# A change to a kernel

A Trainium2 kernel in raw Bass. Each change is traced through the code before it is run; then its result is given, and at the end why.

## The inputs

From the reference program:

~~~python
D_MODEL = 1024
BATCH = 1
SEQ = 256
DEPTH = 2
CHUNK = 64
N_A_LAYERS = DEPTH // 2
N_B_LAYERS = DEPTH - N_A_LAYERS
M_HEADS = 4
M_QK_DIM = D_MODEL // (2 * M_HEADS)
M_V_DIM = D_MODEL // M_HEADS
M_QK_WIDTH = M_HEADS * M_QK_DIM
M_V_WIDTH = M_HEADS * M_V_DIM
M_IN_WIDTH = 2 * M_QK_WIDTH + 2 * M_V_WIDTH + 2 * M_HEADS
GATE_SOFTCAP = 15.0
MH_NORM_EPS = 1e-6
A_HEADS = 16
A_KV_HEADS = 4
A_HEAD_DIM = D_MODEL // A_HEADS
A_GROUP = A_HEADS // A_KV_HEADS
A_KV_WIDTH = A_KV_HEADS * A_HEAD_DIM
WINDOW = 128
WINDOW_CHUNKS = WINDOW // CHUNK
ROPE_THETA = 10000.0
N_EXPERTS = 16
N_GROUPS = 4
EXPERTS_PER_GROUP = N_EXPERTS // N_GROUPS
TOP_K = 2
D_FF_EXPERT = D_MODEL // 2
DN_ALPHA = (2.0 * DEPTH) ** 0.25
DN_BETA = (8.0 * DEPTH) ** -0.25
LN_EPS = 1e-5
kernel_name = 'yoco_mlstm_swa_sink_grouped_moe_deepnorm'
~~~

The reference program's inputs, by name, type and shape:

~~~text
x: float32 [1, 256, 1024]
w_in_a: float32 [1, 1024, 3080]
b_gates_a: float32 [1, 8]
mh_norm_a: float32 [1, 1024]
w_out_a: float32 [1, 1024, 1024]
w_kv_shared: float32 [1024, 512]
w_q_b: float32 [1, 1024, 1024]
sinks_b: float32 [1, 16]
w_out_b: float32 [1, 1024, 1024]
w_router: float32 [1024, 16]
b_router: float32 [16]
w_gu: float32 [2, 16, 1024, 1024]
w_down: float32 [2, 16, 512, 1024]
ln_g: float32 [2, 2, 1024]
ln_b: float32 [2, 2, 1024]
~~~

## The kernel

This version passes the check below. Parts that the changes do not touch are left out, as marked.

~~~python
import concourse.bass as bass
from concourse import mybir
from contextlib import ExitStack
F32 = mybir.dt.float32
I32 = mybir.dt.int32
ACT = mybir.ActivationFunctionType
ALU = mybir.AluOpType
AX_X = mybir.AxisListType.X
SEQ, D = 256, 1024
P = 128
NT = SEQ // P
KC = D // P
HALF = 512
# ... lines 14 to 16 left out
A_HEADS, A_KV, DH, CHUNK = 16, 4, 64, 64
PAIRS = A_HEADS // 2
KV_W = A_KV * DH
EXPERTS, GROUPS, FF = 16, 4, 512
# ... lines 21 to 25 left out
START = 2
U = 4
TURNS = EXPERTS // U
ALPHA = 4.0 ** 0.25
CAP = 15.0
LN_EPS, MH_EPS = 1e-5, 1e-6
LOW = -1.0e30
NG, ND = 4, 2
G_MIX = [0, 20]
# ... lines 35 to 37 left out
def build(nc, x, w_in_a, b_gates_a, mh_norm_a, w_out_a, w_kv_shared, w_q_b, sinks_b, w_out_b,
          w_router, b_router, w_gu, w_down, ln_g, ln_b, rope, out):
    ctx = ExitStack()
    with ctx:
        def sb(name, shape, dt=F32):
            return ctx.enter_context(nc.sbuf_tensor(name, shape, dt))
        def sem(name):
            return ctx.enter_context(nc.semaphore(name))
        big = [sb(f"big{n}", [P, KC, D]) for n in range(NG)]
        small = [sb(f"small{n}", [P, FC, D]) for n in range(ND)]
        ident = sb("ident", [P, P])
# ... lines 49 to 56 left out
        hT = sb("hT", [P, KC, SEQ])
        bufA = sb("bufA", [P, 2048])
        bufB = sb("bufB", [P, 2048])
        bufC = sb("bufC", [P, 1536])
# ... lines 61 to 67 stand in the diff
        w_gate = v_shift[:, :, :].rearrange("p t n -> p (t n)")[:, 0:KC * GW].rearrange("p (k n) -> p k n", k=KC)
        qkT = bufA[:, :].rearrange("p (g n) -> p g n", g=8)
        gate_o = bufA[:, :].rearrange("p (t n) -> p t n", t=NT)
        val = bufB[:, :].rearrange("p (t n) -> p t n", t=NT)
        wts = bufC[:, :].rearrange("p (h n) -> p h n", h=M_HEADS)
        lane = [bufC[0:M_HEADS, n * SEQ:(n + 1) * SEQ] for n in range(6)]
# ... lines 74 to 80 stand in the diff
        probT = [bufA[:, 1024 + n * 512:1024 + (n + 1) * 512] for n in range(2)]
        res = gate_o
        xe = [bufB[:, 0:1024].rearrange("p (k s) -> p k s", k=KC),
              hT[:, 4:8, :].rearrange("p k n -> p (k n)").rearrange("p (k s) -> p k s", k=KC)]
# ... lines 85 to 89 left out
        heT = bufC[:, 1280:1536]
        spill_w = hT[:, 0:4, :].rearrange("p k n -> p (k n)")
        r_logit = st[:, 0:32]
        r_prob = st[:, 32:64].rearrange("p (t e) -> p t e", t=NT)
# ... lines 94 to 99 stand in the diff
        oh = ro[:, 2, :].rearrange("p (t e) -> p t e", t=NT)
        pos = sb("pos", [P, EXPERTS, NT])
        gate = sb("gate", [P, EXPERTS, NT])
        extra_f = sb("extra_f", [P, 4])
        extra = sb("extra", [P, 1], I32)
        ln = st[:, 0:40].rearrange("p (t n) -> p t n", t=NT)
        pb = [ctx.enter_context(nc.psum_tensor(f"pb{n}", [P, HALF], F32)) for n in range(8)]
        big_in = [[sem(f"big_in{n}_{q}") for q in range(4)] for n in range(NG)]
        small_in = [[sem(f"small_in{n}_{q}") for q in range(2)] for n in range(ND)]
        x_in = [sem(f"x_in{t}") for t in range(NT)]
        gates_w_in, params_in = sem("gates_w_in"), sem("params_in")
        gate_zero = sem("gate_zero")
        consts = sem("consts")
        turned = sem("turned")
        hT_dve, hT_act = sem("hT_dve"), sem("hT_act")
        qk_done, qk_sb = sem("qk_done"), sem("qk_sb")
        gates_done, gates_read = sem("gates_done"), sem("gates_read")
        v_done, v_sb = sem("v_done"), sem("v_sb")
        lanes_ready = sem("lanes_ready")
        small_T, small_sb = sem("small_T"), sem("small_sb")
        m_bcast, s_done = sem("m_bcast"), sem("s_done")
        w_arg, w_exp, w_masked, p_ready = sem("w_arg"), sem("w_exp"), sem("w_masked"), sem("p_ready")
        o_done, o_sb, mh_bcast = sem("o_done"), sem("o_sb"), sem("mh_bcast")
        den_done, den_inv = sem("den_done"), sem("den_inv")
        num_done, sq_done, hn_ready = sem("num_done"), sem("sq_done"), sem("hn_ready")
# ... lines 125 to 130 stand in the diff
        x_got, x_sb = sem("x_got"), sem("x_sb")
        gu_done, silu_done, he_ready = sem("gu_done"), sem("silu_done"), sem("he_ready")
        heT_done, heT_sb, back_sb = sem("heT_done"), sem("heT_sb"), sem("back_sb")
        mh_used, num_sb, std_ready, rms_in, rms_std, gated = (
            sem("mh_used"), sem("num_sb"), sem("std_ready"), sem("rms_in"), sem("rms_std"), sem("gated"))
        inv_ready = sem("inv_ready")
# ... lines 137 to 143 stand in the diff
        sc_done, mx_ready, e_done, es_done, pn_ready, pT_done, pT_sb, pv_done, outT_sb = (
            sem("sc_done"), sem("mx_ready"), sem("e_done"), sem("es_done"), sem("pn_ready"), sem("pT_done"),
            sem("pT_sb"), sem("pv_done"), sem("outT_sb"))
        shift_zero = sem("shift_zero")
        dch, ach = sem("dch"), sem("ach")
        stored = sem("stored")
# ... lines 150 to 154 left out
        SCB = [[[0, 1], [4, 5]], [[2, 3], [6, 7]]]
        SC_ORDER = [(t, par, jj) for t in range(NT) for jj in range(2) for par in range(2)]
        @block.sync
        def _(sp):
            def load_big(n, src):
                buf, sems, _ = big_at(n)
                v = src.rearrange("(k p) n -> p k n", p=P)
                for q in range(4):
                    sp.dma_start(buf[:, 2 * q:2 * q + 2, :], v[:, 2 * q:2 * q + 2, :]).then_inc(sems[q], 16)
            def load_small(n, src):
                buf, sems, _ = small_at(n)
                v = src.rearrange("(k p) n -> p k n", p=P)
                for q in range(2):
                    sp.dma_start(buf[:, 2 * q:2 * q + 2, :], v[:, 2 * q:2 * q + 2, :]).then_inc(sems[q], 16)
            for t in range(NT):
                sp.dma_start(h[:, t, :], x[0, t * P:(t + 1) * P, :]).then_inc(x_in[t], 16)
# ... lines 171 to 178 left out
            for l in range(2):
# ... lines 180 to 185 left out
                if l == 0:
                    load_dn(0)
                    load_dn(1)
                    sp.wait_ge(qk_done, 8)
                    load_gu(0)
                    sp.wait_ge(v_done, 4)
                    load_gu(1)
                    sp.wait_ge(o_done, 4)
                    load_gu(2)
                    sp.wait_ge(mix_done, 4)
                    load_gu(3)
                else:
                    sp.wait_ge(y_done, DONE - 1)
# ... lines 199 to 201 left out
                    for q in range(2):
                        sp.dma_start(bv[:, 4 * q:4 * q + 4, :], v[:, 4 * q:4 * q + 4, :]).then_inc(sems[q], 16)
                    sp.wait_ge(gu_done, DONE)
# ... lines 205 to 208 left out
                    sp.wait_ge(y_done, DONE)
                    load_dn(0)
                    sp.wait_ge(q_done, 4)
                    load_gu(2)
                    sp.wait_ge(qT_done, 4)
                    load_dn(1)
                    sp.wait_ge(mix_done, 12)
                    load_gu(3)
                def next_gu(e, i=0):
                    sp.wait_ge(gu_done, i * U + (DONE + e - 3))
                    load_gu(i * U + e, e)
                def next_dn(e, i=0):
                    sp.wait_ge(y_done, i * U + (DONE + e - 1))
# ... lines 222 to 234 left out
                for e in range(e + 1, EXPERTS):
                    next_dn(e)
                s = ov[l]
# ... lines 238 to 244 stand in the diff
                            for k in range(KC + FC):
                                sp.wait_ge(s["w_used"], n0 + (k + START))
                                src = (w_gu[l, bass.ds(e, 1), k * P:(k + 1) * P, :] if k < KC else
# ... lines 248 to 256 stand in the diff
            nc.gpsimd.memset(ident[:, :], 0.0).then_inc(consts, 1)
            nc.gpsimd.memset(zero[:, :], 0.0).then_inc(consts, 1)
            pool.wait_ge(consts, 3)
            nc.gpsimd.affine_select(out=ident[:, :], in_=ident[:, :], compare_op=ALU.not_equal, fill=1.0, base=0,
# ... lines 261 to 272 left out
            for hd in range(M_HEADS):
                pool.wait_ge(w_exp, hd + 1)
                for blk in range(2):
                    d = wts[:, hd, 256 * blk:256 * blk + P]
                    nc.gpsimd.tensor_tensor(d, d, tri[:, :], ALU.mult).then_inc(w_masked, 1)
            for n in range(8):
# ... lines 279 to 281 left out
                nc.gpsimd.tensor_tensor(p3, p3, st[:, o + 16:o + 20].rearrange("p (s o) -> p s o", o=1).to_broadcast([P, 4, P]),
                                        ALU.mult).then_inc(pn_ready, 1)
        NCONST = 7 + (USED < SLOTS)
        @block.tensor
        def _(pe):
            mm = nc.tensor.matmul
# ... lines 288 to 290 left out
            def turn(src, n, t, j, bank0):
                for kk in range(4):
                    k = 4 * j + kk
# ... lines 294 to 299 stand in the diff
            def project(n, t, c, bank, done):
                w = big_at(n)[0]
                for k in range(KC):
                    if t == 0 and c == 0 and k % 2 == 0:
                        wait_big(n, k // 2)
                    last = mm(pb[bank][:, :], hT[:, k, t * P:(t + 1) * P], w[:, k, c * HALF:(c + 1) * HALF],
                              start=k == 0, stop=k == KC - 1)
                last.then_inc(done, 1)
# ... lines 308 to 361 left out
            for t in range(NT):
                for hd in range(M_HEADS):
                    c = t * M_HEADS + hd
                    for s in range(t + 1):
                        lo = (s + t) * P
                        last = mm(pb[7][:, c:c + 1], wts[:, hd, lo:lo + P], ones[:, 0:1], start=s == 0, stop=s == t)
            last.then_inc(den_done, 1)
            for hd in range(M_HEADS):
                for t in range(NT):
                    for s in range(t + 1):
                        lo = (s + t) * P
# ... lines 373 to 379 stand in the diff
                last = bcast_row(bank, 8, c)
            last.then_inc(mh_bcast, 1)
            pe.wait_ge(w_arg, 2 * M_HEADS)
            project(2, 1, 0, 5, o_done)
# ... lines 384 to 389 left out
            for c in range(2):
                project(3, 0, c, c, mix_done)
            pe.wait_ge(gated, 2)
            for j in range(2):
# ... lines 394 to 412 stand in the diff
                       skip_group_check=True)
                pe.wait_ge(chosen, l + 1)
                mm(pb[1][:, 0:16], tri[:, :], oh[:, 0, :], start=True, stop=True)
                mm(pb[1][:, 16:32], ones[:, 0:1].to_broadcast([P, P]), oh[:, 0, :], start=True, stop=False)
# ... lines 417 to 430 stand in the diff
                            last.then_inc(x_got, 1)
                def gate_up(u, i, E0, P0):
                    n = G_EXP[l] + u
                    w = big_at(n)[0]
                    pe.wait_ge(he_ready, E0 + u)
                    for k in range(KC):
                        if k % 2 == 0:
                            wait_big(n, k // 2, i)
                        if u % 2 == 0 and k % 4 == 0:
                            pe.wait_ge(x_sb, (P0 + u // 2) * 2 + (k // 4 + 1 - START))
# ... lines 441 to 446 left out
                def inner_T(u, E0, P0):
                    pe.wait_ge(he_ready, E0 + (u + 1))
                    pe.wait_ge(heT_sb, E0 + u)
                    if u % 2:
                        pe.wait_ge(pickg_ready, P0 + (u // 2 + 1))
                    else:
                        pe.wait_ge(back_sb, P0 + u // 2)
# ... lines 454 to 477 left out
                def scatter(m, E0, P0, last_one):
                    pe.wait_ge(y_sb, (E0 + 2 * m) * 2 + (4 - START))
                    pe.wait_ge(back_sb, P0 + (m + 1))
                    for t in range(NT):
                        for c in range(2):
                            ins = mm(pb[4 + 2 * t + c][:, :], back[:, t * P:(t + 1) * P],
                                     ye[:, c * HALF:(c + 1) * HALF], start=False, stop=last_one,
                                     skip_group_check=True)
                            if last_one:
                                ins.then_inc(mix_done, 1)
                def one_turn(i, first, final):
                    E0 = EXPERTS * l + i * U + START
                    P0 = PAIRS_E * l + i * 2 + START
                    for m in range(2):
# ... lines 492 to 506 left out
                        elif not (final and m == 0):
                            gather(m + 2, P0, range(4))
                        down(b, i, E0)
                        if over:
                            pe.wait_ge(back_sb, P0 + (m + 1))
# ... lines 512 to 518 stand in the diff
                with pe.Fori(1, TURNS - 1) as i:
                    one_turn(i, False, False)
                one_turn(TURNS - 1, False, True)
                overflow(l)
                bcast_row(2, 4 + 2 * l + 1, 1).then_inc(ln_rows, 1)
            def overflow(l):
# ... lines 525 to 531 stand in the diff
                            pe.wait_ge(s["pick"], n + 1)
                            for half in range(2):
                                if half:
# ... lines 535 to 542 left out
                            for k in range(KC):
                                pe.wait_ge(s["w_in"], (n * (KC + FC) + (k + 1)) * 16)
# ... lines 545 to 559 left out
                            for kk in range(FC):
                                pe.wait_ge(s["w_in"], (n * (KC + FC) + (KC + kk + 1)) * 16)
                                hf, jj = kk // 2, kk % 2
# ... lines 563 to 575 left out
                    bcast_row(0, 2 * l + 1, 1)
                    bcast_row(3, 4 + 2 * l + 1, 0)
            def big_zero(b):
# ... lines 579 to 587 stand in the diff
                wait_hT(3, t)
                for k in range(KC):
                    if t == 0 and k % 4 == 0:
# ... lines 591 to 596 left out
            for g in range(A_KV):
                for t in range(NT):
                    c = (g % 2) * SEQ + t * P
                    last = nc.tensor.transpose(pb[4 + g // 2][:, c:c + P],
                                               kdup[:, t, g, :, :].rearrange("p d n -> p (d n)"), ident[:, :])
                if g % 2:
                    last.then_inc(kT_done, 1)
            def turn_q(t):
# ... lines 605 to 631 stand in the diff
                    t, par, jj = SC_ORDER[n]
                    pe.wait_ge(pn_ready, n + 1)
                    for s in range(4):
# ... lines 635 to 652 stand in the diff
            project(G_MIX[1], 1, 0, 2, q_done)
            attend(0)
            project(G_MIX[1], 1, 1, 3, q_done)
# ... lines 656 to 658 left out
            wo = G_MIX[1] + 1
            pe.wait_ge(outT_sb, 2)
            project(wo, 0, 0, 0, mix_done)
            attend(4)
            project(wo, 0, 1, 1, mix_done)
# ... lines 664 to 671 stand in the diff
            A = nc.scalar.activation
            n_ach = [0]
            def link(ins):
                n_ach[0] += 1
                ins.then_inc(ach, 1)
                act.wait_ge(ach, n_ach[0])
# ... lines 678 to 685 left out
            def take_hT(n, t, bank0):
                act.wait_ge(turned, 4 * n + 2 * t + 2)
                A(hT[:, 4:8, t * P:(t + 1) * P], pb[bank0 + 2 * t + 1][:, :].rearrange("p (k n) -> p k n", k=4),
                  ACT.Copy).then_inc(hT_act, 1)
            def ln_std_part(n, t):
                act.wait_ge(ln_std_in, NT * n + t + 1)
                A(ln[:, t, 15:16], ln[:, t, 14:15], ACT.Sqrt).then_inc(ln_std, 1)
            for t in range(NT):
                take_hT(0, t, 4)
            act.dma_start(rows[0:4, :], ln_g.rearrange("l w n -> (l w) n")).then_inc(params_in, 16)
            act.dma_start(rows[4:8, :], ln_b.rearrange("l w n -> (l w) n")).then_inc(params_in, 16)
# ... lines 697 to 703 stand in the diff
                act.wait_ge(qk_done, 2 * (g // 2) + 2)
                A(qkT[:, g, :], pb[g // 2][:, (g % 2) * SEQ:(g % 2 + 1) * SEQ], ACT.Copy,
# ... lines 706 to 708 left out
            A(tanh_rows, pb[4][0:GW, 0:SEQ], ACT.Tanh, bias=b_gate[:, 0:1], scale=1.0 / CAP).then_inc(gates_read, 1)
            act.wait_ge(gates_read, 1)
            link(A(lane[2], tanh_rows[32:GW, :], ACT.Exp, scale=-CAP))
            A(lane[2], lane[2], ACT.Ln, bias=ones[0:M_HEADS, 0:1]).then_inc(a2d, 1)
            for n, bank in enumerate((5, 6, 7, 4)):
                act.wait_ge(v_done, n + 1)
                A(val[:, n // 2, (n % 2) * HALF:(n % 2 + 1) * HALF], pb[bank][:, :], ACT.Copy).then_inc(v_sb, 1)
            act.wait_ge(d2a, 2)
            A(st[:, 8:16], st[:, 8:16], ACT.Exp).then_inc(a2d, 1)
            for hd in range(M_HEADS):
                act.wait_ge(w_arg, 2 * hd + 2)
                A(wts[:, hd, :], wts[:, hd, :], ACT.Exp).then_inc(w_exp, 1)
            def o_gate(n, bank):
                act.wait_ge(o_done, n + 1)
                A(gate_o[:, n // 2, (n % 2) * HALF:(n % 2 + 1) * HALF], pb[bank][:, :], ACT.Sigmoid).then_inc(o_sb, 1)
# ... lines 724 to 727 left out
            for hd in range(M_HEADS):
                act.wait_ge(num_done, hd + 1)
                for t in range(NT):
                    c = t * M_HEADS + hd
                    A(wts[:, hd, t * P:t * P + M_V], pb[hd][:, t * M_V:(t + 1) * M_V], ACT.Square,
                      scale=st[:, 16 + c:17 + c], accum_out=st[:, 24 + c:25 + c]).then_inc(sq_done, 1)
                    act.wait_ge(sq_done, hd * 2 + t + 1)
            act.wait_ge(rms_in, 1)
            A(st[:, 32:40], st[:, 32:40], ACT.Sqrt).then_inc(rms_std, 1)
            act.wait_ge(std_ready, 1)
            for t in range(NT):
                for hd in range(M_HEADS):
                    c = 40 + t * M_HEADS + hd
                    A(val[:, t, hd * M_V:(hd + 1) * M_V], pb[hd][:, t * M_V:(t + 1) * M_V], ACT.Copy,
                      scale=st[:, c:c + 1]).then_inc(num_sb, 1)
            o_gate(2, 5)
# ... lines 744 to 759 stand in the diff
                    act.wait_ge(y_done, E0 + (u + 1))
                    A(ye[p:p + 64, HALF:2 * HALF], pb[2][64:128, :], ACT.Copy).then_inc(y_sb, 1)
                def silu(u, E0):
                    act.wait_ge(gu_done, E0 + (u + 1))
                    A(act_g[u % 2], pb[0][:, 0:256], ACT.Silu).then_inc(silu_done, 1)
                def one_turn(i, final):
                    E0 = EXPERTS * l + i * U + START
                    P0 = EXPERTS // 2 * l + i * 2 + START
                    for m in range(2):
# ... lines 769 to 771 left out
                        if not over:
                            take_x(m + 1, P0, 1)
                            silu(2 * m + 2, E0)
                            if not final:
                                take_x(m + 2, P0, 0)
# ... lines 777 to 783 stand in the diff
                    one_turn(i, False)
                one_turn(TURNS - 1, True)
                s = ov[l]
                rounds = act.value_load(extra[0:1, 0:1], min_val=0, max_val=3)
                with act.If(rounds > 0):
                    with act.Fori(0, rounds) as j:
                        with act.Fori(0, EXPERTS) as e:
                            n = j * EXPERTS + e
                            for half in range(2):
                                act.wait_ge(s["x"], n * 2 + (half + 1))
                                A(xe[0][:, 4 * half:4 * half + 4, :].rearrange("p k s -> p (k s)"), pb[1][:, :], ACT.Copy
                                  ).then_inc(s["xs"], 1)
                            act.wait_ge(s["w_used"], n * (KC + FC) + (KC + START))
                            A(act_g[0], pb[0][:, 0:256], ACT.Silu).then_inc(s["silu"], 1)
# ... lines 798 to 803 left out
            for t in range(NT):
# ... lines 805 to 808 left out
                A(v_shift[64:128, t, :], pb[t][0:64, KV_W:2 * KV_W], ACT.Copy).then_inc(v_split, 1)
            for b in range(2):
                act.wait_ge(kT_done, b + 1)
                A(kT[:, 2 * b:2 * b + 2, :].rearrange("p g n -> p (g n)"), pb[4 + b][:, :], ACT.Copy).then_inc(kT_sb, 1)
# ... lines 813 to 820 stand in the diff
                act.wait_ge(mx_ready, n + 1)
                if n >= 2:
# ... lines 823 to 828 left out
                A(st[:, o + 8:o + 12], st[:, o + 8:o + 12], ACT.Exp).then_inc(e_done, 1)
            take_qT(0)
            for n in range(4):
                exps(n)
# ... lines 833 to 840 stand in the diff
            V = nc.vector
            n_dch = [0]
            def link(ins):
                n_dch[0] += 1
                ins.then_inc(dch, 1)
                dve.wait_ge(dch, n_dch[0])
            def take_hT(n, t, bank0):
                dve.wait_ge(turned, 4 * n + 2 * t + 1)
                V.tensor_copy(hT[:, 0:4, t * P:(t + 1) * P], pb[bank0 + 2 * t][:, :].rearrange("p (k n) -> p k n", k=4)
                              ).then_inc(hT_dve, 1)
            def ln_sum(n, t, src, bank0):
# ... lines 852 to 864 stand in the diff
                for c in range(2):
                    cc = slice(c * HALF, (c + 1) * HALF)
                    V.scalar_tensor_tensor(out=src[:, t, cc], in0=src[:, t, cc], scalar=ln[:, t, 12:13],
                                           in1=pb[g_banks[c]][:, :], op0=ALU.subtract, op1=ALU.mult)
                dve.wait_ge(ln_std, NT * n + t + 1)
# ... lines 870 to 878 stand in the diff
                take_hT(0, t, 4)
            dve.wait_ge(gates_w_in, 64)
            V.tensor_scalar(b_gate[:, :], b_gate[:, :], 1.0 / CAP, None, ALU.mult).then_inc(d2a, 1)
# ... lines 882 to 887 left out
            V.tensor_tensor(lane[5], lane[1], lane[2], ALU.subtract).then_inc(lanes_ready, 1)
            dve.wait_ge(small_T, 1)
            link(V.tensor_copy(st[:, 0:8], pb[4][:, 0:8]))
            V.tensor_scalar(st[:, 8:16], pb[4][:, 8:16], 88.0, None, ALU.min).then_inc(d2a, 1)
# ... lines 892 to 894 left out
            for hd in range(M_HEADS):
                mb = pb[5 + hd // 2][:, (hd % 2) * SEQ:(hd % 2 + 1) * SEQ]
                V.tensor_scalar(wts[:, hd, 0:SEQ], mb, st[:, hd:hd + 1], 0.0, ALU.add, ALU.min).then_inc(w_arg, 1)
                V.tensor_scalar(wts[:, hd, SEQ:SEQ + P], mb[:, P:SEQ], st[:, 4 + hd:5 + hd], 0.0, ALU.add, ALU.min
                                ).then_inc(w_arg, 1)
            for hd in range(M_HEADS):
                dve.wait_ge(s_done, hd + 1)
                dve.wait_ge(w_masked, 2 * hd + 2)
                V.tensor_tensor(wts[:, hd, :], wts[:, hd, :], pb[hd][:, 0:SEQ + P], ALU.mult).then_inc(p_ready, 1)
# ... lines 904 to 909 left out
            V.reciprocal(st[:, 16:24], st[:, 40:48]).then_inc(den_inv, 1)
            dve.wait_ge(sq_done, 8)
            V.tensor_scalar(st[:, 32:40], st[:, 24:32], 1.0 / M_V, MH_EPS, ALU.mult, ALU.add).then_inc(rms_in, 1)
            dve.wait_ge(rms_std, 1)
            link(V.reciprocal(st[:, 40:48], st[:, 32:40]))
            V.tensor_tensor(st[:, 40:48], st[:, 40:48], st[:, 16:24], ALU.mult).then_inc(std_ready, 1)
            dve.wait_ge(mh_bcast, 1)
            for t in range(NT):
                for c, bank in ((0, 7), (1, 4)):
                    cc = slice(c * HALF, (c + 1) * HALF)
                    dve.wait_ge(o_sb, 2 * t + c + 1)
                    dve.wait_ge(num_sb, M_HEADS * (t + 1))
                    link(V.tensor_tensor(gate_o[:, t, cc], gate_o[:, t, cc], pb[bank][:, :], ALU.mult))
                    ins = V.tensor_tensor(val[:, t, cc], val[:, t, cc], gate_o[:, t, cc], ALU.mult)
                ins.then_inc(gated, 1)
                take_hT(1, t, 0)
# ... lines 926 to 939 stand in the diff
                link(V.reciprocal(r_s[:, 4:6], r_s[:, 2:4]))
                link(V.tensor_tensor(r_prob, lg, b3(r_s[:, 4:6], 16), ALU.mult))
                link(V.tensor_tensor(r_sel, r_prob, b_rt[:, :].rearrange("p (o e) -> p o e", o=1).to_broadcast([P, NT, 16]), ALU.add))
                s4 = st[:, 64:96].rearrange("p (q a b) -> p q a b", a=2, b=2)
                hi = r_logit[:, 0:16].rearrange("p (q a) -> p q a", a=2)
                lo = r_logit[:, 16:32].rearrange("p (q a) -> p q a", a=2)
# ... lines 946 to 969 left out
                V.tensor_tensor(oh, oh1, oh2, ALU.add).then_inc(chosen, 1)
# ... lines 971 to 980 left out
            def count_rounds(l):
# ... lines 982 to 985 left out
                V.tensor_copy(extra[:, :], extra_f[:, 1:2]).then_inc(lists, 1)
# ... lines 987 to 993 left out
            def experts(l):
                def one_turn(i, final):
                    E0 = EXPERTS * l + i * U + START
                    P0 = EXPERTS // 2 * l + i * 2 + START
                    for m in range(2):
# ... lines 999 to 1001 left out
                        if not final:
                            dve.wait_ge(x_got, (P0 + m) * 2 + (2 - START))
                            dve.wait_ge(pickg_ready, P0 + (m + 1))
# ... lines 1005 to 1012 left out
                def times_up(u, E0):
                    dve.wait_ge(silu_done, E0 + (u + 1))
                    V.tensor_tensor(act_g[u % 2], act_g[u % 2], pb[0][:, 256:512], ALU.mult).then_inc(he_ready, 1)
# ... lines 1016 to 1020 left out
                def take_y(u, E0):
                    p = (u % 2) * 64
                    dve.wait_ge(y_done, E0 + (u + 1))
                    V.tensor_copy(ye[p:p + 64, 0:HALF], pb[2][0:64, :]).then_inc(y_sb, 1)
# ... lines 1025 to 1038 left out
            def overflow(l):
                s = ov[l]
                rounds = dve.value_load(extra[0:1, 0:1], min_val=0, max_val=3)
                with dve.If(rounds > 0):
                    with dve.Fori(0, rounds) as j:
                        V.tensor_scalar(pos[:, :, :], pos[:, :, :], float(USED), None, ALU.subtract).then_inc(s["dve"], 1)
                        with dve.Fori(0, EXPERTS) as e:
# ... lines 1046 to 1051 left out
                            V.tensor_tensor(act_g[0], act_g[0], pb[0][:, 256:512], ALU.mult).then_inc(s["he"], 1)
# ... lines 1053 to 1055 left out
                            dve.wait_ge(s["w_used"], n * (KC + FC) + (KC + FC + START))
                            V.tensor_copy(ye[0:64, 0:HALF], pb[2][0:64, :])
                            V.tensor_copy(ye[0:64, HALF:2 * HALF], pb[2][64:128, :]).then_inc(s["ys"], 1)
                            dve.wait_ge(s["z"], n + 1)
                            dve.wait_ge(s["zs"], n * 4 + START)
                            for t in range(NT):
                                for c in range(2):
                                    cc = slice(c * HALF, (c + 1) * HALF)
# ... lines 1064 to 1073 stand in the diff
                    ln_sum(2 * l + 1, t, res, 4)
                overflow(l)
                for t in range(NT):
# ... lines 1077 to 1100 left out
                       ).then_inc(q_rotd, 1)
            inv = float(DH) ** -0.5
            def soft_in(n):
# ... lines 1104 to 1118 stand in the diff
                link(V.tensor_tensor(st[:, o:o + 4], st[:, o + 8:o + 12], st[:, o + 12:o + 16], ALU.add))
                V.reciprocal(st[:, o + 16:o + 20], st[:, o:o + 4]).then_inc(inv_ready, 1)
            def soft_T(n):
                t, par, jj = SC_ORDER[n]
                dve.wait_ge(pT_done, n + 1)
# ... lines 1124 to 1130 stand in the diff
                rotate_q(0, c)
            for n0 in (0, 4):
                for n in range(n0, n0 + 4):
                    soft_in(n)
                for nn in (n0, n0 + 2):
# ... lines 1136 to 1139 left out
                    if n0 == 0:
                        rotate_q(1, nn // 2)
                    take_out(nn + 1)
# ... lines 1143 to 1148 stand in the diff
def kernel(**inputs):
    import numpy as _np
    import concourse.bacc as _bacc
# ... lines 1152 to 1168 left out
~~~

## The check

Each version is built for the chip and then run in the instruction-level simulator with its race detector on. The run must end, and the outputs must be finite and agree with the reference within bounds. A version can fail by a data race, a semaphore race, a deadlock, NaN or inf, wrong values, a read of memory that it has not written, or a refusal by the build. The simulator fills memory that was never written with NaN and refuses most reads of bytes that still belong to an earlier tile.

## Change 1, to the kernel above

~~~diff
--- before.py
+++ after.py
@@ -61,7 +61,7 @@
         v_shift = sb("v_shift", [P, NT, KV_W])
         w_rt = sb("w_rt", [P, KC, EXPERTS])
         b_rt = sb("b_rt", [P, EXPERTS])
-        sink = sb("sink", [P, A_HEADS])
+        sink = sb("sink", [P, A_HEADS // 2])
         b_gate = sb("b_gate", [GW, 1])
         cs = sb("cs", [P, NT, DH])
         st = sb("st", [P, 160])
@@ -74,7 +74,7 @@
         tanh_rows = bufC[0:GW, 0:SEQ]
         kdup = bufB[:, 0:1024].rearrange("p (t g d n) -> p t g d n", t=NT, g=A_KV, d=2)
         q_rot = [bufA[:, 0:1024], small[D_KV % ND][:, 0, :]]
-        qT = bufB[:, :].rearrange("p (j n) -> p j n", j=PAIRS)
+        qT = bufB[:, :].rearrange("p (g c r q) -> p g c r q", g=A_KV, c=SEQ // CHUNK, r=2)
         kT = bufC[:, 0:1024].rearrange("p (g n) -> p g n", g=A_KV)
         v_tok = bufC[:, 1024:1536].rearrange("p (t n) -> p t n", t=NT)
         prob = [bufA[:, n * 512:(n + 1) * 512] for n in range(2)]
@@ -94,6 +94,7 @@
         r_sel = st[:, 64:96].rearrange("p (t e) -> p t e", t=NT)
         r_a = st[:, 96:128].rearrange("p (t e) -> p t e", t=NT)
         r_s = st[:, 128:160]
+        lgT = bufC[0:EXPERTS, 0:SEQ]
         ro = bufC[:, 1280:1376].rearrange("p (a n) -> p a n", a=3)
         oh1 = ro[:, 0, :].rearrange("p (t e) -> p t e", t=NT)
         oh2 = ro[:, 1, :].rearrange("p (t e) -> p t e", t=NT)
@@ -125,6 +126,7 @@
         a2d, d2a = sem("a2d"), sem("d2a")
         mix_done = sem("mix_done")
         ln_rows, ln_std_in, ln_std, ln_ready = sem("ln_rows"), sem("ln_std_in"), sem("ln_std"), sem("ln_ready")
+        lgT_done, lgT_sb = sem("lgT_done"), sem("lgT_sb")
         logits, rt_exp_in, rt_exp, chosen, placed, lists = (
             sem("logits"), sem("rt_exp_in"), sem("rt_exp"), sem("chosen"), sem("placed"), sem("lists"))
         pick_ready, pickg_ready = sem("pick_ready"), sem("pickg_ready")
@@ -137,7 +139,6 @@
         y_done, y_sb = sem("y_done"), sem("y_sb")
         ov = [{n: sem(f"ov{l}_{n}") for n in ("w_in", "w_used", "pick", "x", "xs", "gu", "silu", "he", "t",
                                                "ts", "y", "ys", "z", "zs", "dve")} for l in range(2)]
-        res_ready, mix_res = sem("res_ready"), sem("mix_res")
         kv_done, v_split, k_rot, q_done, q_rotd, kT_done, kT_sb, qT_done, qT_sb, q_moved = (
             sem("kv_done"), sem("v_split"), sem("k_rot"), sem("q_done"), sem("q_rotd"), sem("kT_done"),
             sem("kT_sb"), sem("qT_done"), sem("qT_sb"), sem("q_moved"))
@@ -238,7 +239,7 @@
                 sp.wait_ge(lists, l + 1)
                 rounds = sp.value_load(extra[0:1, 0:1], min_val=0, max_val=3)
                 with sp.If(rounds > 0):
-                    sp.wait_ge(res_ready, 4 * (l + 1))
+                    sp.wait_ge(s["dve"], 1)
                     with sp.Fori(0, rounds) as j:
                         with sp.Fori(0, EXPERTS) as e:
                             n0 = (j * EXPERTS + e) * (KC + FC)
@@ -248,9 +249,11 @@
                                        w_down[l, bass.ds(e, 1), (k - KC) * P:(k - KC + 1) * P, :])
                                 sp.dma_start(spill_w, src.rearrange("a p n -> (a p) n")).then_inc(s["w_in"], 16)
             for t in range(NT):
-                sp.wait_ge(ln_ready, 3 * NT + t + 1)
-                sp.dma_start(out[0, t * P:(t + 1) * P, :], h[:, t, :]).then_inc(stored, 16)
-            sp.wait_ge(stored, 16 * NT)
+                for c in range(2):
+                    sp.wait_ge(ln_ready, 2 * (3 * NT + t) + c + 1)
+                    sp.dma_start(out[0, t * P:(t + 1) * P, c * HALF:(c + 1) * HALF],
+                                 h[:, t, c * HALF:(c + 1) * HALF]).then_inc(stored, 16)
+            sp.wait_ge(stored, 16 * 2 * NT)
         @block.gpsimd
         def _(pool):
             nc.gpsimd.memset(ones[:, :], 1.0).then_inc(consts, 1)
@@ -294,6 +297,10 @@
                     last = nc.tensor.transpose(pb[bank0 + 2 * t + j][:, kk * P:(kk + 1) * P],
                                                src[:, t, k * P:(k + 1) * P], ident[:, :])
                 last.then_inc(turned, 1)
+            def turn_h(n, ln_no, t, bank0):
+                for j in range(2):
+                    pe.wait_ge(ln_ready, 2 * (NT * ln_no + t) + j + 1)
+                    turn(h, n, t, j, bank0)
             def wait_hT(n, t):
                 pe.wait_ge(hT_dve, 2 * n + t + 1)
                 pe.wait_ge(hT_act, 2 * n + t + 1)
@@ -373,7 +380,7 @@
                         last = mm(pb[hd][:, t * M_V:(t + 1) * M_V], wts[:, hd, lo:lo + P],
                                   val[:, s, hd * M_V:(hd + 1) * M_V], start=s == 0, stop=s == t)
                 last.then_inc(num_done, 1)
-            pe.wait_ge(params_in, 16 * 8)
+            pe.wait_ge(params_in, 16 * 9)
             pe.wait_ge(o_sb, 2)
             pe.wait_ge(den_inv, 1)
             for c, bank in ((0, 7), (1, 4)):
@@ -394,19 +401,24 @@
                 turn(val, 1, 1, j, 0)
             ln_bcast(0, 0, 4, 6)
             wait_hT(1, 1)
-            for c in range(2):
-                project(3, 1, c, 2 + c, mix_done)
+            project(3, 1, 0, 2, mix_done)
+            turn_h(2, 0, 0, 0)
+            project(3, 1, 1, 3, mix_done)
             PAIRS_E = EXPERTS // 2
             def moe(l):
                 for t in range(NT):
-                    pe.wait_ge(ln_ready, 2 * NT * l + t + 1)
-                    for j in range(2):
-                        turn(h, 2 + 2 * l, t, j, 0)
-                for t in range(NT):
+                    if t:
+                        turn_h(2 + 2 * l, 2 * l, t, 0)
                     wait_hT(2 + 2 * l, t)
                     for k in range(KC):
-                        last = mm(pb[0][:, t * EXPERTS:(t + 1) * EXPERTS], hT[:, k, t * P:(t + 1) * P],
-                                  w_rt[:, k, :], start=k == 0, stop=k == KC - 1)
+                        last = mm(pb[2 * t][0:EXPERTS, 0:P], w_rt[:, k, :], hT[:, k, t * P:(t + 1) * P],
+                                  start=k == 0, stop=k == KC - 1)
+                    last.then_inc(lgT_done, 1)
+                    if t:
+                        for tt in range(NT):
+                            pe.wait_ge(lgT_sb, NT * l + tt + 1)
+                            last = nc.tensor.transpose(pb[1][:, tt * EXPERTS:(tt + 1) * EXPERTS],
+                                                       lgT[:, tt * P:(tt + 1) * P], ident[0:EXPERTS, 0:EXPERTS])
                 last.then_inc(logits, 1)
                 for b in range(4):
                     mm(pb[4 + b][:, :], zero[:, 0:1].to_broadcast([P, P]), big_zero(b), start=True, stop=False,
@@ -417,14 +429,14 @@
                 mm(pb[1][:, 16:32], tri[:, :], oh[:, 1, :], start=False, stop=True)
                 mm(pb[1][:, 32:48], ones[:, 0:1].to_broadcast([P, P]), oh[:, 0, :], start=True, stop=False)
                 mm(pb[1][:, 32:48], ones[:, 0:1].to_broadcast([P, P]), oh[:, 1, :], start=False, stop=True).then_inc(placed, 1)
-                def gather(m, P0, ks):
+                def gather(m, P0, ks, bank=1):
                     for k in ks:
                         if k == 0:
                             pe.wait_ge(pick_ready, P0 + (m + 1))
-                        if k % 4 == 0:
+                        if k % 4 == 0 and bank == 1:
                             pe.wait_ge(x_sb, (P0 + m) * 2 + (k // 4 - START))
                         for t in range(NT):
-                            last = mm(pb[1][:, (k % 4) * P:(k % 4 + 1) * P], h[:, t, k * P:(k + 1) * P],
+                            last = mm(pb[bank][:, (k % 4) * P:(k % 4 + 1) * P], h[:, t, k * P:(k + 1) * P],
                                       pick[m % 2][:, t, :, :].rearrange("p e s -> p (e s)"),
                                       start=t == 0, stop=t == NT - 1)
                         if k % 4 == 3:
@@ -512,7 +524,8 @@
                             bcast_row(3, 4 + 2 * l + 1, 0)
                             scatter(m, E0, P0, True)
                 P1, E1 = PAIRS_E * l + START, EXPERTS * l + START
-                gather(0, P1, range(KC))
+                gather(0, P1, range(4))
+                gather(0, P1, range(4, KC), bank=3)
                 gate_up(0, 0, E1, P1)
                 gather(1, P1, range(4))
                 one_turn(0, True, False)
@@ -525,7 +538,7 @@
                 s = ov[l]
                 rounds = pe.value_load(extra[0:1, 0:1], min_val=0, max_val=3)
                 with pe.If(rounds > 0):
-                    pe.wait_ge(res_ready, 4 * (l + 1))
+                    pe.wait_ge(s["dve"], 1)
                     with pe.Fori(0, rounds) as j:
                         with pe.Fori(0, EXPERTS) as e:
                             n = j * EXPERTS + e
@@ -579,9 +592,7 @@
                 return zero[:, 0:1].to_broadcast([P, HALF])
             moe(0)
             for t in range(NT):
-                pe.wait_ge(ln_ready, NT + t + 1)
-                for j in range(2):
-                    turn(h, 3, t, j, 4)
+                turn_h(3, 1, t, 4)
             kvw, kvs, kvf = small_at(D_KV)
             kvw = kvw[:, :, :].rearrange("p a (b n) -> p (a b) n", b=2)
             for t in range(NT):
@@ -605,27 +616,27 @@
                 for jj in range(2):
                     pe.wait_ge(q_rotd, 2 * t + jj + 1)
                     if t:
-                        pe.wait_ge(qT_sb, 2)
+                        pe.wait_ge(qT_sb, 4)
                     for n in range(4):
                         j = 4 * jj + n
                         last = nc.tensor.transpose(pb[6 + jj][:, n * P:(n + 1) * P], q_rot[t][:, j * P:(j + 1) * P],
                                                    ident[:, :])
                     last.then_inc(qT_done, 1)
             def score(t):
-                pe.wait_ge(qT_sb, 2 * t + 2)
+                pe.wait_ge(qT_sb, 4 * t + 4)
                 for (tt, par, jj) in SC_ORDER:
                     if tt != t:
                         continue
                     b = SCB[t][par][jj]
-                    for n in range(4):
-                        j = 4 * jj + n
+                    for gg in range(2):
                         for ci in range(2):
-                            c = 2 * t + ci
+                            g, c = 2 * jj + gg, 2 * t + ci
                             lo = max(0, c - 1) * CHUNK
                             hi = (c + 1) * CHUNK
-                            last = mm(pb[b][ci * 64:(ci + 1) * 64, (n + 1) * P - (hi - lo):(n + 1) * P],
-                                      qT[par * 64:(par + 1) * 64, j, c * CHUNK:(c + 1) * CHUNK],
-                                      kT[par * 64:(par + 1) * 64, j // 2, lo:hi], start=True, stop=True)
+                            end = (2 * gg + ci + 1) * P
+                            last = mm(pb[b][:, end - (hi - lo):end],
+                                      qT[par * 64:(par + 1) * 64, g, c, :, :].rearrange("p r q -> p (r q)"),
+                                      kT[par * 64:(par + 1) * 64, g, lo:hi], start=True, stop=True)
                     last.then_inc(sc_done, 1)
             def attend(n0):
                 for n in (n0, n0 + 1):
@@ -635,18 +646,18 @@
                         last = nc.tensor.transpose(pb[SCB[t][par][jj]][:, s * P:(s + 1) * P],
                                                    prob[n % 2][:, s * P:(s + 1) * P], ident[:, :])
                     last.then_inc(pT_done, 1)
-                for n in (n0, n0 + 1):
-                    t, par, jj = SC_ORDER[n]
-                    pe.wait_ge(pT_sb, n + 1)
-                    pv = probT[n % 2].rearrange("p (s q) -> p s q", s=4)
-                    o = pb[SCB[t][0][jj]][par * 64:(par + 1) * 64, :].rearrange("p (s q) -> p s q", s=4)
-                    for gg in range(2):
-                        g = 2 * jj + gg
-                        for ci in range(2):
+                pe.wait_ge(pT_sb, n0 + 2)
+                for gg in range(2):
+                    for ci in range(2):
+                        for n in (n0, n0 + 1):
+                            t, par, jj = SC_ORDER[n]
+                            o = pb[SCB[t][0][jj]][par * 64:(par + 1) * 64, :].rearrange("p (s q) -> p s q", s=4)
                             vw = v_tok if ci else v_shift
+                            g, slot = 2 * jj + gg, 2 * gg + ci
                             last = mm(o[:, 2 * gg:2 * gg + 2, ci * 64:(ci + 1) * 64], vw[:, t, g * DH:(g + 1) * DH],
-                                      pv[:, 2 * gg:2 * gg + 2, ci * 64:(ci + 1) * 64], start=True, stop=True)
-                    last.then_inc(pv_done, 1)
+                                      probT[n % 2][:, slot * P:(slot + 1) * P].rearrange("p (r q) -> p r q", r=2),
+                                      start=True, stop=True)
+                last.then_inc(pv_done, 1)
             turn_q(0)
             pe.wait_ge(kT_sb, 2)
             score(0)
@@ -664,8 +675,9 @@
             attend(6)
             ln_bcast(1, 0, 4, 6)
             pe.wait_ge(outT_sb, 4)
-            for c in range(2):
-                project(wo, 1, c, 2 + c, mix_done)
+            project(wo, 1, 0, 2, mix_done)
+            turn_h(4, 2, 0, 0)
+            project(wo, 1, 1, 3, mix_done)
             moe(1)
         @block.scalar
         def _(act):
@@ -697,7 +709,10 @@
             act.dma_start(rows[8:9, :], mh_norm_a).then_inc(params_in, 16)
             act.dma_start(w_rt[:, :, :], w_router.rearrange("(k p) n -> p k n", p=P)).then_inc(params_in, 16)
             act.dma_start(b_rt[:, :], b_router.rearrange("(a n) -> a n", a=1).to_broadcast([P, EXPERTS])).then_inc(params_in, 16)
-            act.dma_start(sink[:, :], sinks_b.to_broadcast([P, A_HEADS])).then_inc(params_in, 16)
+            for r in range(2):
+                act.dma_start(sink[64 * r:64 * r + 64, :].rearrange("p (g a) -> p g a", a=2),
+                              sinks_b.rearrange("o (g r a) -> r o g a", r=2, a=2)[r].to_broadcast([64, A_KV, 2])
+                              ).then_inc(params_in, 16)
             for a in range(2):
                 act.dma_start(cs[:, :, a * 32:(a + 1) * 32], rope[a].rearrange("(t p) n -> p t n", p=P)).then_inc(params_in, 16)
             for g in range(8):
@@ -744,16 +759,20 @@
             take_hT(1, 0, 0)
             o_gate(3, 6)
             take_hT(1, 1, 0)
-            for t in range(NT):
-                ln_std_part(0, t)
+            ln_std_part(0, 0)
+            take_hT(2, 0, 0)
+            ln_std_part(0, 1)
             def moe(l):
                 for t in range(NT):
-                    take_hT(2 + 2 * l, t, 0)
+                    if t:
+                        take_hT(2 + 2 * l, t, 0)
+                    act.wait_ge(lgT_done, NT * l + t + 1)
+                    A(lgT[:, t * P:(t + 1) * P], pb[2 * t][0:EXPERTS, 0:P], ACT.Copy).then_inc(lgT_sb, 1)
                 act.wait_ge(rt_exp_in, l + 1)
                 A(r_logit, r_logit, ACT.Exp).then_inc(rt_exp, 1)
-                def take_x(m, P0, half):
+                def take_x(m, P0, half, bank=1):
                     act.wait_ge(x_got, (P0 + m) * 2 + (half + 1 - START))
-                    A(xe[m % 2][:, 4 * half:4 * half + 4, :].rearrange("p k s -> p (k s)"), pb[1][:, :], ACT.Copy
+                    A(xe[m % 2][:, 4 * half:4 * half + 4, :].rearrange("p k s -> p (k s)"), pb[bank][:, :], ACT.Copy
                       ).then_inc(x_sb, 1)
                 def take_y(u, E0):
                     p = (u % 2) * 64
@@ -777,7 +796,7 @@
                         take_y(2 * m + 1, E0)
                 P1, E1 = EXPERTS // 2 * l + START, EXPERTS * l + START
                 for half in range(2):
-                    take_x(0, P1, half)
+                    take_x(0, P1, half, bank=1 + 2 * half)
                 silu(0, E1)
                 take_x(1, P1, 0)
                 with act.Fori(0, TURNS - 1) as i:
@@ -813,8 +832,10 @@
             def take_qT(t):
                 for jj in range(2):
                     act.wait_ge(qT_done, 2 * t + jj + 1)
-                    A(qT[:, 4 * jj:4 * jj + 4, t * P:(t + 1) * P], pb[6 + jj][:, :].rearrange("p (j n) -> p j n", j=4),
-                      ACT.Copy).then_inc(qT_sb, 1)
+                    for ci in range(2):
+                        A(qT[:, 2 * jj:2 * jj + 2, 2 * t + ci, :, :],
+                          pb[6 + jj][:, :].rearrange("p (g r c q) -> p g r c q", g=2, r=2, c=2)[:, :, :, ci, :],
+                          ACT.Copy).then_inc(qT_sb, 1)
             def exps(n):
                 t, par, jj = SC_ORDER[n]
                 b = SCB[t][par][jj]
@@ -833,8 +854,9 @@
             take_qT(1)
             for n in range(4, 8):
                 exps(n)
-            for t in range(NT):
-                ln_std_part(2, t)
+            ln_std_part(2, 0)
+            take_hT(4, 0, 0)
+            ln_std_part(2, 1)
             moe(1)
         @block.vector
         def _(dve):
@@ -852,13 +874,10 @@
                 for c in range(2):
                     dve.wait_ge(mix_done, 4 * n + 2 * t + c + 1)
                     cc = slice(c * HALF, (c + 1) * HALF)
-                    V.scalar_tensor_tensor(out=src[:, t, cc], in0=h[:, t, cc], scalar=ALPHA,
-                                           in1=pb[bank0 + 2 * t + c][:, :], op0=ALU.mult, op1=ALU.add
-                                           ).then_inc(res_ready if n % 2 else mix_res, 1)
+                    link(V.scalar_tensor_tensor(out=src[:, t, cc], in0=h[:, t, cc], scalar=ALPHA,
+                                                in1=pb[bank0 + 2 * t + c][:, :], op0=ALU.mult, op1=ALU.add))
+                    link(V.bn_stats(ln[:, t, 6 * c:6 * c + 6], src[:, t, cc]))
             def ln_tile(n, t, src, g_banks, b_banks):
-                dve.wait_ge(res_ready if n % 2 else mix_res, 4 * (n // 2) + 2 * t + 2)
-                for c in range(2):
-                    link(V.bn_stats(ln[:, t, 6 * c:6 * c + 6], src[:, t, c * HALF:(c + 1) * HALF]))
                 link(V.bn_aggr(ln[:, t, 12:14], ln[:, t, 0:12]))
                 V.tensor_scalar(ln[:, t, 14:15], ln[:, t, 13:14], LN_EPS, None, ALU.add).then_inc(ln_std_in, 1)
                 dve.wait_ge(ln_rows, n + 1)
@@ -870,9 +889,8 @@
                 link(V.reciprocal(ln[:, t, 16:17], ln[:, t, 15:16]))
                 for c in range(2):
                     cc = slice(c * HALF, (c + 1) * HALF)
-                    ins = V.scalar_tensor_tensor(out=h[:, t, cc], in0=src[:, t, cc], scalar=ln[:, t, 16:17],
-                                                 in1=pb[b_banks[c]][:, :], op0=ALU.mult, op1=ALU.add)
-                ins.then_inc(ln_ready, 1)
+                    V.scalar_tensor_tensor(out=h[:, t, cc], in0=src[:, t, cc], scalar=ln[:, t, 16:17],
+                                           in1=pb[b_banks[c]][:, :], op0=ALU.mult, op1=ALU.add).then_inc(ln_ready, 1)
             for first in (pick_ready, pickg_ready, he_ready, heT_sb, back_sb, y_sb, ov[0]["zs"], ov[1]["zs"]):
                 dve.sem_inc(first, START)
             for t in range(NT):
@@ -926,14 +944,15 @@
             for t in range(NT):
                 ln_sum(0, t, h, 0)
                 ln_tile(0, t, h, (4, 5), (6, 7))
+                take_hT(2, t, 0)
             def route(l):
                 def b3(ap, n):
                     return ap.rearrange("p (t o) -> p t o", o=1).to_broadcast([P, NT, n])
                 lg = r_logit.rearrange("p (t e) -> p t e", t=NT)
                 dve.wait_ge(logits, l + 1)
-                dve.wait_ge(params_in, 16 * 8)
-                link(V.reduce_max(r_s[:, 0:2], pb[0][:, 0:32].rearrange("p (t e) -> p t e", t=NT), AX_X))
-                V.tensor_tensor(lg, pb[0][:, 0:32].rearrange("p (t e) -> p t e", t=NT), b3(r_s[:, 0:2], 16),
+                dve.wait_ge(params_in, 16 * 9)
+                link(V.reduce_max(r_s[:, 0:2], pb[1][:, 0:32].rearrange("p (t e) -> p t e", t=NT), AX_X))
+                V.tensor_tensor(lg, pb[1][:, 0:32].rearrange("p (t e) -> p t e", t=NT), b3(r_s[:, 0:2], 16),
                                 ALU.subtract).then_inc(rt_exp_in, 1)
                 dve.wait_ge(rt_exp, l + 1)
                 link(V.reduce_sum(r_s[:, 2:4], lg, AX_X))
@@ -1064,10 +1083,13 @@
                                     V.tensor_tensor(res[:, t, cc], res[:, t, cc], pb[4 + 2 * t + c][:, :], ALU.add
                                                     ).then_inc(s["zs"], 1)
                     dve.wait_ge(s["zs"], rounds * (EXPERTS * 4) + START)
+                    for t in range(NT):
+                        for c in range(2):
+                            last = V.bn_stats(ln[:, t, 6 * c:6 * c + 6], res[:, t, c * HALF:(c + 1) * HALF])
+                    last.then_inc(s["dve"], 1)
+                    dve.wait_ge(s["dve"], rounds * (EXPERTS + 1) + 1)
                     V.tensor_copy(extra_f[:, 3:4], extra_f[:, 1:2])
             def moe(l):
-                for t in range(NT):
-                    take_hT(2 + 2 * l, t, 0)
                 route(l)
                 experts(l)
                 for t in range(NT):
@@ -1104,15 +1126,16 @@
                 t, par, jj = SC_ORDER[n]
                 b = SCB[t][par][jj]
                 o = 20 * (n % 4)
-                sk = sink[:, 8 * jj + par:8 * jj + 8:2]
+                sk = sink[:, :].rearrange("p (g a) -> p g a", a=2)[:, 2 * jj:2 * jj + 2, par:par + 1].to_broadcast([P, 2, 2])
+                gc = lambda i: st[:, o + i:o + i + 4].rearrange("p (g c) -> p g c", g=2)
                 dve.wait_ge(sc_done, n + 1)
                 pr = pb[b][:, :].rearrange("p (s k) -> p s k", s=4)
                 if t == 0:
-                    link(V.memset(pr[0:64, :, 0:64], LOW))
+                    link(V.memset(pb[b][:, :].rearrange("p (g c k) -> p g c k", g=2, c=2)[:, :, 0, 0:64], LOW))
                 link(V.reduce_max(st[:, o:o + 4], pr, AX_X))
-                link(V.scalar_tensor_tensor(out=st[:, o:o + 4], in0=st[:, o:o + 4], scalar=inv, in1=sk, op0=ALU.mult, op1=ALU.max))
+                link(V.scalar_tensor_tensor(out=gc(0), in0=gc(0), scalar=inv, in1=sk, op0=ALU.mult, op1=ALU.max))
                 V.tensor_scalar(st[:, o + 4:o + 8], st[:, o:o + 4], -1.0, None, ALU.mult)
-                V.tensor_tensor(st[:, o + 8:o + 12], sk, st[:, o:o + 4], ALU.subtract).then_inc(mx_ready, 1)
+                V.tensor_tensor(gc(8), sk, gc(0), ALU.subtract).then_inc(mx_ready, 1)
             def soft_out(n):
                 o = 20 * (n % 4)
                 dve.wait_ge(e_done, 5 * (n + 1))
@@ -1124,7 +1147,7 @@
                 V.tensor_copy(probT[n % 2], pb[SCB[t][par][jj]][:, :]).then_inc(pT_sb, 1)
             def take_out(n):
                 t, _, jj = SC_ORDER[n]
-                dve.wait_ge(pv_done, n + 1)
+                dve.wait_ge(pv_done, (n + 1) // 2)
                 V.tensor_copy(hT[:, 4 * jj:4 * jj + 4, t * P:(t + 1) * P],
                               pb[SCB[t][0][jj]][:, :].rearrange("p (j n) -> p j n", j=4)).then_inc(outT_sb, 1)
             for c in range(2):
@@ -1143,6 +1166,7 @@
             for t in range(NT):
                 ln_sum(2, t, h, 0)
                 ln_tile(2, t, h, (4, 5), (6, 7))
+                take_hT(4, t, 0)
             moe(1)
 _INS = ['x', 'w_in_a', 'b_gates_a', 'mh_norm_a', 'w_out_a', 'w_kv_shared', 'w_q_b', 'sinks_b', 'w_out_b',
         'w_router', 'b_router', 'w_gu', 'w_down', 'ln_g', 'ln_b']
~~~

### Trace

1. Hunks in order.
- `sink` is 8 wide; `qT` views bufB as (g c r q); `lgT` = bufC[0:16, 0:256].
- New `lgT_done`, `lgT_sb`; `res_ready`, `mix_res` removed.
- SP and PE overflow wait on `s["dve"]`; output is stored in halves; `ln_ready` counts two per tile.
- `turn_h`; `params_in` 8 to 9; the tile 0 turn sits between the tile 1 projections.
- Router logits come out transposed in pb[0]/pb[2] and turn back into pb[1].
- First gather uses banks 1 and 3.
- Scores, PV, `take_qT`, `soft_in`, `take_out` are re-laid.
- `bn_stats` moves into `ln_sum`, with a repeat in `overflow`.

2. `params_in`. The DMAs are rows (3), `w_rt`, `b_rt`, sink (now 2), cs (2): 9, total 144. Both printed waits say `16 * 9`, and only the full total gives that value. The Trainium skill (DMA: Bandwidth & Descriptors) warns that two DMAs sharing a semaphore make intermediate values meaningless; 144 is not intermediate.

3. Sink contents. `"o (g r a) -> r o g a"` gives head 4g+2r+a. Pair j = 2g+r, half par = a. Partitions 64r..64r+63 hold [4,2] for their r, and the source [1,4,2] broadcasts to [64,4,2]. `sk` picks g in 2jj..2jj+1 and a = par, broadcast over c: [P,2,2], matching `gc`.

4. `qT` view. 4*4*2*64 = 2048 columns. `take_qT` source bank 6+jj has column n*128 + ci*64 + q with n = 2gg+r, so "(g r c q)"[..., ci, :] is [P,2,2,64], as is the destination. jj=0 writes columns 0..1023, where `kdup` lay; ACT has waited `kT_done` for both banks before `take_qT(0)`, so the kdup reads are finished. `qT_sb` is 4 per t: `turn_q(1)` waits 4, `score(t)` waits 4t+4, i.e. 4 and 8.

5. Scores. The stationary operand is 64 x 128 (r q), keys are 64 or 128 wide, and output rows are r*64+q in slot 2gg+ci. For c=0: lo=0, hi=64, end=128, columns 64..127; columns 0..63 stay unwritten. Does the memset cover them? `[:, :, 0, 0:64]` of (g c k) covers both g with c=0 on all partitions. For c=1, lo=0, hi=128. For c=3, lo=128, hi=256. Every slot is complete. Different par, hence different row tiles, go to different banks in SCB, so no two row tiles share a bank.

6. PV. Transposed slot rows are keys of chunks c-1, c; ci=0 takes `v_shift`, ci=1 `v_tok`. Columns (r q) land in o[:, 2gg:2gg+2, ci*64:...], pairs 2gg+r. Output bank SCB[t][0][jj] held par 0's probability transposes: PE now waits `pT_sb` n0+2, so DVE has read both. The two par values are column tiles of one bank on disjoint partitions, and every matmul is a single start/stop write. `pv_done` is one per attend: `take_out(1,3,5,7)` wait 1,2,3,4. Is `probT[0]` overwritten early by `soft_T(2)`? `take_out(1)` at the end of the nn=0 trip waits for PV; the four loop lines before it are left out, though the trip order is printed.

7. LN and turn interleave, n=0. PE: banks 0,1 hold the tile 0 projection, then bank 2 at `mix_done` 3, then `turn_h(2, 0, 0, 0)` waits `ln_ready` 1 and 2. DVE's `ln_sum(0,0)` reads of banks 0,1 are linked before those increments, so writing banks 0,1 is safe. j=0 reads h columns 0..511, exactly half 0. Could this cycle? DVE `ln_tile(0,0)` needs `ln_rows` 1 (`ln_bcast` issued earlier) and `ln_std`, which ACT issues before `take_hT(2,0,0)`. Then DVE waits `turned` 9, ACT 10: 4n+2t+1 and +2. Nothing among these needs project(3,1,1). It runs next, giving `mix_done` 4 for `ln_sum(0,1)`, and ACT reaches `ln_std_part(0,1)` after the copy. No cycle.

8. hT overlap. `take_hT(2,0)` writes columns 0..127 while project(3,1,1) reads 128..255. Tile 0's projections precede the turn; the Trainium skill (TensorE: Matmul & The Clock Gate) states that matmuls complete in program order, so `turned` 9 covers them.

9. Router, l=0. `wait_hT(2,0)` means bank 0 was read by DVE and bank 1 by ACT; logits t=0 go to pb[0][0:16,0:128]. Tile 1 turns into banks 2,3 after `ln_ready` 3,4, which also ends DVE's reads of banks 4..7. Logits t=1 go to pb[2] after `wait_hT(2,1)`. Back transposes write pb[1] columns 0..15 and 16..31 after `lgT_sb` 1, 2. ACT order is lgT 0, `take_hT(2,1)`, lgT 1: PE does not wait for lgT until both logits are issued. `logits` rides on the last transpose, and DVE reads pb[1]. PE rewrites pb[1] only after `chosen`, downstream of `rt_exp`. At l=1 the values are `lgT_done` 3,4 and `lgT_sb` 3,4.

10. Does `lgT` overwrite live bufC? At l=0 it overlays `wts`: PE's reads precede `num_done`, and ACT's Square writes were waited through `sq_done`. At l=1 it overlays `kT`, read by scores earlier on PE. Pick buffers, some on left-out lines, are filled after `placed`.

11. First gather. Bank 3 was last read by ACT `take_hT(2+2l,1)`, covered by `wait_hT`. The second half skips the `x_sb` wait, but `take_x(0, P1, 1, bank=3)` reads the matching bank. `gather(1)` waits x_sb (P1+1)*2-2, which is both halves copied. `gate_up(0)` waits the same at k=4, so any later bank 3 use is after the copy.

12. `ln_ready` counts: n=1 gives 5..8, n=2 9..12, n=3 13..16. `turn_h(3,1,t,4)` waits 5,6,7,8; `turn_h(4,2,t,0)` 9..12; SP 13..16, `stored` 64 = 16*2*2. KV projection into low banks follows the wait for 8, after DVE's last read of LN rows. Left-out waits on `ln_ready` cannot be judged.

13. n=2. project(wo,1,0,2) follows `outT_sb` 4; turn_h(4) goes into banks 0,1 after the linked `ln_sum(2,0)`. ACT has the same order as at n=0. `mix_done` reaches 12 as SP expects.

14. Overflow. `s["dve"]` 1 comes from DVE's first instruction after the linked `ln_sum`, so banks 4..7 and `res` are settled, as `res_ready` ensured. The repeated `bn_stats` replaces stale statistics after `zs`. The wait `rounds * 17 + 1` assumes one increment per round plus one per expert; the per-expert line is left out. VectorE's queue is strict FIFO per the Trainium skill's PSUM page, and the increment rides on the last `bn_stats`, so its completion covers the others.

15. The `bn_stats` now precede `overflow` and `ln_tile`. ln tile 0 is st[0:20], tile 1 st[20:40]; each STT and stats is linked before its reader. Softmax users of st ended before `take_out(7)`. No live column is hit.

16. No fault follows from the printed lines. The riskiest access is the early turn of h tile 0 into banks 0,1, closed by `pe.wait_ge(ln_ready, 2 * (NT * ln_no + t) + j + 1)` together with the links in `ln_sum`. The residual risk is the overflow count and left-out waits. The forecast is a pass.

Verdict before the run: it passes the check (chance of passing: 83 in 100).

### Result

The version passed the check.

## Why change 1 passed

A near version deadlocked:

~~~text
DeadlockException: Deadlock detected!
simulate(): machine quiescent with 61 timeline(s) still parked — deadlock:
  core 0 I-2077: parked on SemWait { wait: SyncWait { sync_type: semaphore, id: 158, ant_name: Some("ln_ready"), wait_mode: sem_ge_imm, wait_value: Some(5), wait_reg: None }, receive_overhead_ns: 29 }
  core 0 I-3528: parked on SemWait
~~~

From that version to this one:

~~~diff
--- before.py
+++ after.py
@@ -1086,5 +1086,8 @@
                     for t in range(NT):
                         for c in range(2):
-                            link(V.bn_stats(ln[:, t, 6 * c:6 * c + 6], res[:, t, c * HALF:(c + 1) * HALF]))
+                            last = V.bn_stats(ln[:, t, 6 * c:6 * c + 6], res[:, t, c * HALF:(c + 1) * HALF])
+                    last.then_inc(s["dve"], 1)
+                    dve.wait_ge(s["dve"], rounds * (EXPERTS + 1) + 1)
+                    V.tensor_copy(extra_f[:, 3:4], extra_f[:, 1:2])
             def moe(l):
                 route(l)
~~~

The easiest place to break is the repeated `bn_stats` in `overflow`. DVE's `link` raises `n_dch[0]` when the kernel is built, adds an increment of `dch`, and waits for the new total. Inside a runtime `If` the build-time count rises whether or not the branch runs.

The near version put `link(V.bn_stats(...))` there, NT x 2 = 4 times. With the branch skipped, `dch` stays 4 short of the next linked wait. DVE then stops at its next link, likely `bn_aggr` in `ln_tile(1, 0, ...)`. The n=0 tiles gave `ln_ready` 1 to 4, so 5 never comes. The message shows exactly a wait for `ln_ready` 5, which on PE is `turn_h(3,1,0,4)`: 2*(2*1+0)+0+1 = 5. The message does not print `rounds`; that it was 0 is inferred, since a taken branch would supply the four increments.

This version uses `last.then_inc(s["dve"], 1)` and `dve.wait_ge(s["dve"], rounds * (EXPERTS + 1) + 1)`. Increment and wait stand in the same branch, the wait takes the runtime value, and `dch` is untouched. PE and SP wait on `s["dve"]` only inside their own branch on the same `extra`. The rule comes from the code.

On a chip. No chip run of this version is shown, and a pass in the simulator leaves that open.

The trace in hindsight. The forecast was right. Step 14 came nearest: it read the new wait and its value, but never tried `rounds` = 0 or asked why these `bn_stats` avoid `link`, the point the near version's deadlock turns on. Step 7's order of turns and step 12's `ln_ready` counts (1 to 4, then 5 to 8) agree with the run. Steps 6, 12 and 14 leaned on left-out lines, and step 14's one increment per expert is not printed. The pass shows that no left-out wait hung the simulated run; whether the overflow branch was ever taken there is not shown, so the value `rounds * 17 + 1` may be not run.

To carry over. When an instruction is added inside a runtime branch, check whether its semaphore helper keeps a count at build time, and follow the later waits with the branch skipped as well as taken.
